# A change to a kernel

A Trainium2 kernel in Tile. Each change is traced through the code before it is run; then its result is given, and at the end why.

## The inputs

From the reference program:

~~~python
D_MODEL = 1024
BATCH = 1
SEQ = 512
DEPTH = 2
HEAD_DIM = 64
BLOCK = 128
ROPE_THETA = 10000.0
EPS = 1e-6
FOX_HEADS = 8
DSA_HEADS = 8
IDX_HEADS = 4
IDX_DIM = 64
DSA_TOPK_MAX = 256
RET_HEADS = 8
SWA_Q_HEADS = 8
SWA_KV_HEADS = 2
SWA_WINDOW = 128
N_BRANCH = 4
BRANCH_WIDTH = 8 * HEAD_DIM
D_FF = 2816
CONV_WIDTH = 3
COL_SIZES = (
    FOX_HEADS * HEAD_DIM, FOX_HEADS * HEAD_DIM, FOX_HEADS * HEAD_DIM, FOX_HEADS,
    DSA_HEADS * HEAD_DIM, HEAD_DIM, HEAD_DIM, IDX_HEADS * IDX_DIM, IDX_DIM, IDX_HEADS,
    RET_HEADS * HEAD_DIM, RET_HEADS * HEAD_DIM, RET_HEADS * HEAD_DIM, RET_HEADS * HEAD_DIM,
    SWA_Q_HEADS * HEAD_DIM, SWA_KV_HEADS * HEAD_DIM, SWA_KV_HEADS * HEAD_DIM,
    N_BRANCH * D_MODEL,
)
N_IN = sum(COL_SIZES)
DEPTH_2 = 1
GRID_W = 64
CTX_LEN = 256
MIX_W = D_MODEL
F_GROUPS = 4
F_DIM = D_MODEL // 8
FOURIER_W = F_GROUPS * F_DIM
GDN_HEADS = 4
GDN_DK = D_MODEL // 8
GDN_DV = D_MODEL // 8
QK_W = GDN_HEADS * GDN_DK
V_W = GDN_HEADS * GDN_DV
def setup_inputs(seed=0):
    out = dict(first_inputs(seed))
    for name, value in second_inputs(seed + 1).items():
        if name != "x":
            out[name + "_2"] = value
    return out
def setup_inputs(seed=0):
    import zlib
    import numpy as np
    out = dict(_drawn_inputs(seed))
    spreads = {}
    factors = {'ret_norm': 4.931,
     'attn_sinks': 35.136,
     'conv_b': 4.493,
     'ctx_2': 4.5,
     'c_ctx_2': 8.0,
     'g_gdn_2': 2.889,
     'forget_bias': 34.28,
     'ffn_norm': 3.412}
    for name, (base, spread) in spreads.items():
        noise = np.random.default_rng([zlib.crc32(name.encode()), seed]).standard_normal(out[name].shape)
        drawn = base * np.exp(spread * noise) if base else spread * noise
        out[name] = __import__('jax').numpy.asarray(drawn.astype(out[name].dtype))
    for name, factor in factors.items():
        out[name] = (out[name] * factor).astype(out[name].dtype)
    return out
~~~

## The kernel

This version passes the check below. Parts that the changes do not touch are left out, as marked.

~~~python
import math
import numpy as np
import concourse.bacc as bacc
import concourse.bass as bass
import concourse.tile as tile
from concourse import mybir
from concourse.bass_utils import run_bass_kernel_spmd
F32 = mybir.dt.float32
FR = mybir.dt.float32r
BF = mybir.dt.bfloat16
I32 = mybir.dt.int32
AF = mybir.ActivationFunctionType
OP = mybir.AluOpType
AX = mybir.AxisListType
PSUM = bass.MemoryType.PSUM
S = 512
D = 1024
KT = 8
NL = 2
NFF = 22
LC = 256
EPS = 1e-6
# ... lines 23 to 26 left out
def _cols_in():
    sizes = (512, 512, 512, 8, 512, 64, 64, 256, 64, 4, 512, 512, 512, 512, 512, 128, 128, 4096)
    names = "qA kA vA fA qB kB vB qI kI wI qC kC vC gC qD kD vD gates".split()
    off, at = {}, 0
# ... lines 31 to 48 left out
def pack(inp):
# ... lines 50 to 52 left out
    A = {}
# ... lines 54 to 91 left out
    A["w2z"] = _tm(w2, np.arange(2048, 2560), 256)
# ... lines 93 to 148 left out
class Prog:
    def __init__(self, tc, A, O):
        self.tc, self.nc, self.A, self.O = tc, tc.nc, A, O
# ... lines 152 to 157 left out
    def tmp(self, shape, name="tmp"):
        return self.wk.tile(shape, F32, name=name, tag="tmp", bufs=6)
# ... lines 160 to 165 left out
        raw = self.wp.tile([128, CW], F32, name="raw", tag="raw", bufs=self.wb[0])
        self.nc.sync.dma_start(raw[:, :n], src)
        return raw
    def wload(self, src, n, into=None):
        nc, wp = self.nc, self.wp
        raw = self.ahead.pop(0) if self.ahead else self.wraw(src, n)
        hi, lo = into or (wp.tile([128, CW], FR, name=nm, tag=nm, bufs=self.wb[1]) for nm in ("whi", "wlo"))
# ... lines 173 to 186 left out
    def product(self, ps, W, H):
        n = len(W)
        for k in range(n):
            self.mm3(ps, W[k], H[k], k == 0, k == n - 1)
    def mm3(self, out, a, b, first, last):
        mm = self.nc.tensor.matmul
        mm(out, a[0], b[0], start=first, stop=False)
        mm(out, a[0], b[1], start=False, stop=False)
        mm(out, a[1], b[0], start=False, stop=last)
    def mmtile(self, shape):
        if not self.both:
            return self.pt(shape, "mm", "mm")
        c = self.flip["mm"] = self.flip.get("mm", 0) + 1
        return self.pt(shape, "mm", "mm" if c % 2 else "s")
    def pt(self, shape, name, tag):
        return self.ps.tile(shape, F32, name=name, tag=tag, bufs=self.banks[tag])
    def split(self, hi, lo, src):
        self.nc.scalar.copy(hi, src)
        self.nc.vector.tensor_sub(lo, src, hi)
    def rsqrt(self, v, shape):
        nc, sm = self.nc, self.sm
        it = sm.tile(shape, I32, name="rq_i", tag="rq_i", bufs=2)
        nc.vector.tensor_scalar(it, v.bitcast(I32), 1, None, op0=OP.logical_shift_right)
        y = sm.tile(shape, F32, name="rq_y", tag="rq_y", bufs=4)
        nc.vector.tensor_scalar(y.bitcast(I32), it, -1.0, float(0x5F3759DF), op0=OP.mult, op1=OP.add)
        for _ in range(3):
            t = sm.tile(shape, F32, name="rq_t", tag="rq_t", bufs=4)
            nc.vector.tensor_mul(t, y, y)
            nc.vector.scalar_tensor_tensor(t, t, -0.5, v, op0=OP.mult, op1=OP.mult)
            y2 = sm.tile(shape, F32, name="rq_y", tag="rq_y", bufs=4)
            nc.vector.scalar_tensor_tensor(y2, t, 1.5, y, op0=OP.add, op1=OP.mult)
            y = y2
        return y
    def rms(self, xs, n=S, scale=1.0 / D, bank="t", tmp=None, between=None, late=None):
        nc, sm = self.nc, self.sm
        nb = n // 128
        tmp = tmp or self.tmp
        acc = tmp([128, S], "sqa")
        for i, x in enumerate(xs):
            x = x() if callable(x) else x
            if i == 0:
                nc.scalar.activation(acc[:, :n], x, AF.Square)
            else:
                sq = tmp([128, S], "sq")
                nc.scalar.activation(sq[:, :n], x, AF.Square)
                nc.vector.tensor_add(acc[:, :n], acc[:, :n], sq[:, :n])
        if between:
            between()
        ss = self.pt([128, 4], "ss", bank)
        for j in range(nb):
            nc.tensor.matmul(ss[:, j:j + 1], acc[:, j * 128:(j + 1) * 128], self.ones[:, :1], start=True, stop=True)
        v = sm.tile([128, 4], F32, name="rms_v", tag="rms_v", bufs=2)
        nc.vector.tensor_scalar(v[:, :nb], ss[:, :nb], scale, EPS, op0=OP.mult, op1=OP.add)
        if late:
            late()
        r = self.rsqrt(v[:, :nb], [128, nb])
        bc = self.pt([128, S], "rbc", bank)
        for j in range(nb):
            nc.tensor.transpose(bc[:, j * 128:(j + 1) * 128], r[:, j:j + 1].to_broadcast([128, 128]), self.ident)
# ... lines 246 to 266 stand in the diff
        bc = self.pt([128, HS], "rbc", "t")
        for j in range(2):
            nc.tensor.transpose(bc[:, j * 128:(j + 1) * 128], r[:, j:j + 1].to_broadcast([128, 128]), self.ident)
        return bc
    def rms2(self, xs, gf):
        nc, sm = self.nc, self.sm
        ss = self.pt([128, 2, 4], "ss2", "t")
        acc = [self.tmp([128, S], "sqa") for _ in range(2)]
        for k, x in enumerate(xs):
            for i in range(2):
                kw = {} if i else dict(scale=gf(k))
                if k == 0:
                    nc.scalar.activation(acc[i], x, AF.Square, **kw)
                else:
                    sq = self.tmp([128, S], "sq")
                    nc.scalar.activation(sq, x, AF.Square, **kw)
                    nc.vector.tensor_add(acc[i], acc[i], sq)
        for i in range(2):
            for j in range(4):
                nc.tensor.matmul(ss[:, i, j:j + 1], acc[i][:, j * 128:(j + 1) * 128], self.ones[:, :1],
                                 start=True, stop=True)
        v = sm.tile([128, 2, 4], F32, name="rms_v2", tag="rms_v2", bufs=1)
        nc.vector.tensor_scalar(v, ss, 1.0 / D, None, op0=OP.mult)
        nc.vector.tensor_scalar(v[:, 1, :], v[:, 1, :], EPS, None, op0=OP.add)
        nc.vector.scalar_tensor_tensor(v[:, 0, :], v[:, 1, :], EPS, v[:, 0, :], op0=OP.mult, op1=OP.add)
        u = self.rsqrt(v.rearrange("p a b -> p (a b)"), [128, 8]).rearrange("p (a b) -> p a b", a=2)
        out = []
        for i in range(2):
            bc = self.pt([128, S], "rbc", "t")
            for j in range(4):
                nc.tensor.transpose(bc[:, j * 128:(j + 1) * 128], u[:, i, j:j + 1].to_broadcast([128, 128]),
                                    self.ident)
            out.append(bc)
        return out
    def setup(self, cx):
        nc, A = self.nc, self.A
        enter = cx.enter_context
        self.cp = enter(self.pool("const"))
        self.xp = enter(self.pool("x"))
        self.hp = enter(self.pool("h"))
        self.wp = enter(self.pool("w"))
        self.wk = enter(self.pool("work"))
        self.sm = enter(self.pool("small"))
        self.cols = self.cp.tile(list(A["cols"].shape), F32, name="cols")
        nc.sync.dma_start(self.cols, A["cols"])
        warm = self.sm.tile([128, 1], F32, name="warm")
        nc.vector.memset(warm, 0.0)
        nc.scalar.activation(warm, warm, AF.Square)
        self.xin, self.ahead = [], []
        for k in range(KT):
            if k in (2, 5):
                o = 512 * (k // 4)
                self.ahead.append(self.wraw(A["wfm"][0][0][:, o:o + 512], 512))
            t = self.xp.tile([128, S], F32, name="x", tag="x", bufs=8)
            nc.sync.dma_start(t, A["xT"][:, k, :])
            self.xin.append(t)
        tri = self.const(self.cp, "tri", [128, 4, 128], A["tri"])
        self.ident, self.ones, self.triu, self.tril = (tri[:, i, :] for i in range(4))
    def setup_late(self):
        nc, A = self.nc, self.A
        pool = self.c1
        self.rows2 = self.const(self.cp, "rows2", [128, 144], A["rows2"].to_broadcast([128, 144]))
# ... lines 329 to 340 left out
    def gain_split(self, xs, gcol):
        nc = self.nc
        H = []
        for k in range(KT):
            hi, lo = self.htiles(k)
            nc.scalar.activation(hi, xs[k], AF.Copy, scale=gcol(k))
            nc.vector.scalar_tensor_tensor(lo, xs[k], gcol(k), hi, op0=OP.mult, op1=OP.subtract)
            H.append((hi, lo))
        return H
    def rms_row(self, xs, bank="t", tmp=None, between=None, late=None):
        bc, r = self.rms(xs, bank=bank, tmp=tmp, between=between, late=late)
# ... lines 352 to 356 left out
    def proj(self, H, src, n=S, W=None):
        ps = self.mmtile([128, n])
        self.product(ps, W or self.blocks(src, KT), H)
        return ps
    def proj_tm(self, H, src, width, evict):
        W = self.blocks(src, KT, width, 2)
        for j in range(4):
            tok = slice(j * 128, (j + 1) * 128)
            ps = self.mmtile([128, width])
            self.product(ps, [(a[:, tok], b[:, tok]) for a, b in H], W)
            evict(j, ps)
    def proj_tm2(self, H, src, width, evict):
        self.both = True
        ps = [self.mmtile([128, width]) for _ in range(4)]
# ... lines 371 to 382 left out
    def roped(self, out, ps, scale=1.0, copies=(), eng=None):
        nc, wk = self.nc, self.wk
        z, sh = (self.ap_.tile([128, S], F32, name="rz", tag="ropes", bufs=4) for _ in range(2))
        if scale == 1.0:
            nc.scalar.copy(z, ps)
        else:
            nc.scalar.activation(z, ps, AF.Copy, scale=scale)
# ... lines 390 to 411 left out
    def attn_head(self, h, score, add, diag, v, Y, Pt=None):
        nc, sm = self.nc, self.sm
# ... lines 414 to 418 left out
        for qb in (3, 2, 1, 0):
# ... lines 420 to 426 left out
            nc.vector.tensor_tensor_reduce(P[:, :n], s[:, :n], add(qb, n), -1.0, 3e38, op0=OP.add, op1=OP.min,
                                           accum_out=nm)
            nc.scalar.activation(P[:, :n], P[:, :n], AF.Exp, bias=nm, scale=-1.0,
                                 accum_out=self.sums[:, qb, i:i + 1])
            Ps[qb] = P
        if i:
# ... lines 433 to 435 left out
            nc.gpsimd.tensor_copy(rx, rs.rearrange("p a b -> p (a b)")[:, :, None].to_broadcast([128, 8, 64]))
        yp = self.pt([128, S], "yp", "y")
        for b in range(4):
# ... lines 439 to 443 left out
            hi, lo = (self.wk.tile([128, S], FR, name="PT", tag="tmp", bufs=6) for _ in range(2))
            self.split(hi[:, :w], lo[:, :w], pt[:, :w])
# ... lines 446 to 454 left out
        if i:
# ... lines 456 to 460 left out
            self.split(Y[0][:, h // 2, :], Y[1][:, h // 2, :], y)
# ... lines 462 to 467 left out
    def ysplit(self, Y, sel, ysb_blocks):
# ... lines 469 to 472 left out
        self.split(sel(Y[0]), sel(Y[1]), pt)
    def ytile(self):
        return (self.ap_.tile([128, 4, S], FR, name="yhi", tag="b8", bufs=8),
                self.ap_.tile([128, 4, S], FR, name="ylo", tag="b8", bufs=8))
    def layer(self, l, xs):
        nc, wk, sm, ps, A = self.nc, self.wk, self.sm, self.ps, self.A
# ... lines 479 to 484 left out
        H = self.gain_split(xs, lambda k: cols[:, c0 + k:c0 + k + 1])
        first = [self.proj(H, wfm[0], W=W), self.proj(H, wfm[1])]
        def evict(j, p):
            self.evicted = nc.scalar.activation(vM[:, j, :], p, AF.Copy, scale=rc[:, j:j + 1])
        vM = cx.tile([128, 4, 196], F32, name="vM", tag="vM", bufs=1)
        values = self.proj_tm2(H, A["wtM"][l][0], 196, evict)
        row, rc = self.rms_row(xs, between=lambda: first.append(self.proj(H, wfm[2])), late=lambda: next(values))
# ... lines 492 to 497 left out
        rows = self.const(cx, "rows", [128, 528], A["rows"][:, l * 528:(l + 1) * 528].to_broadcast([128, 528]))
# ... lines 499 to 502 left out
        qI = cx.tile([128, 4, S], FR, name="qI", tag="b8", bufs=8)
# ... lines 504 to 508 left out
        kB = [cx.tile([128, S], FR, name="kB", tag=f"kB{i}", bufs=1) for i in range(2)]
        kf = self.side([128, S], "kf")
        kI = [cx.tile([128, S], FR, name="kI", tag="kI", bufs=1), cx.tile([128, S], FR, name="kI", tag="ysb", bufs=2)]
# ... lines 512 to 515 left out
        next(values, None)
        with self.tc.issue_after(self.evicted.ins):
            self.split(kI[0], kI[1], ki)
            self.split(kB[0], kB[1], kf)
        self.lo_dve = False
        vB = cx.tile([128, 4, 2, 64], FR, name="vB", tag="vB", bufs=1)
        self.split(vB[:, :, 0, :], vB[:, :, 1, :], vM[:, :, 0:64])
# ... lines 523 to 526 left out
        v = [cx.tile([128, 4, 4, 2, 64], FR, name="vA", tag="b8", bufs=8) for _ in range(2)]
        lf = sm.tile([128, 4, 8], F32, name="lf", tag="lf", bufs=1)
        def eva(j, p, i):
            p4 = p[:, :256].rearrange("p (h e) -> p h e", h=4)
            nc.scalar.activation(v[i][:, j, :, 0, :], p4, AF.Copy, scale=rc[:, j:j + 1])
# ... lines 532 to 534 left out
        for i in range(2):
            self.proj_tm(H, A["wtA"][l][i], 260, lambda j, p: eva(j, p, i))
        M = [None]
        for qb in range(1, 4):
            n = (qb + 1) * 128
            acc = cx.tile([128, n], F32, name=f"M{qb}", tag=f"M{qb}", bufs=1)
            M.append(acc)
            for h in range(4):
# ... lines 543 to 546 left out
                if h == 0:
                    nc.vector.tensor_scalar(acc, t[:, :n], wI[:, qb, 0:1], 0.0, op0=OP.mult, op1=OP.add)
                else:
                    nc.vector.scalar_tensor_tensor(acc, t[:, :n], wI[:, qb, h:h + 1], acc, op0=OP.mult, op1=OP.add)
            nc.gpsimd.affine_select(acc[:, n - 128:], acc[:, n - 128:], pattern=[[-1, 128]],
# ... lines 552 to 562 left out
        nc.vector.tensor_add(lf, lf, fb[:, None, :].to_broadcast([128, 4, 8]))
        ex = sm.tile([128, 4, 8], F32, name="lfe", tag="lfe", bufs=1)
        nc.scalar.activation(ex, lf, AF.Abs)
        nc.scalar.activation(ex, ex, AF.Exp, scale=-1.0)
# ... lines 567 to 570 left out
        before = sm.tile([128, 4, 8], F32, name="lfb", tag="lfe", bufs=1)
# ... lines 572 to 576 left out
        nc.tensor.matmul(fp, self.ones, before, start=False, stop=True)
# ... lines 578 to 581 left out
        Y = self.ytile()
        for h in range(8):
            pb = (h % 2) * 64
            fbp = self.pt([128, S], "fbp", "t")
            for j in range(4):
                nc.tensor.transpose(fbp[:, j * 128:(j + 1) * 128], F[:, j, h:h + 1].to_broadcast([128, 128]),
# ... lines 588 to 593 left out
            self.attn_head(h, score, lambda b, n: nF[:, :n], True,
                           lambda b: v[h // 4][:, b, h % 4].rearrange("p a e -> p (a e)"), Y)
            if h == 1:
                pick(M[3])
        YA = Y
        q = [cx.tile([128, 4, S], FR, name="qB", tag="b8", bufs=8) for _ in range(2)]
        for j in range(4):
            z = self.side([128, S], "zq")
            self.roped(z, self.proj(H, wfm[11 + j]), scale=0.125)
            for i in range(2):
                self.stack(q[j // 2][:, (2 * j + i) % 4], z, i)
        Y = self.ytile()
        merged = [None] * KT
        for h in range(8):
            def score(s, qb, n, stop):
                self.score(s, q[h // 4][:, h % 4, qb * 128:(qb + 1) * 128], [t[:, :n] for t in kB], stop)
            self.attn_head(h, score, lambda b, n: M[b] if b else self.maskf, False,
                           lambda b: vB[:, b].rearrange("p a e -> p (a e)"), Y,
                           cx.tile([128, 4, S], F32, name="PB", tag="b8", bufs=8))
            self.merge(l, 0, H, YA, merged, (h,))
        YB = Y
# ... lines 615 to 620 left out
        for j in range(4):
            self.roped(k[:, j, :], self.proj(H, wfm[19 + j]), scale=0.125)
        v = cx.tile([128, 4, 512], F32, name="vC", tag="b8", bufs=8)
        gc = cx.tile([128, 4, 512], F32, name="gC", tag="b8", bufs=8)
        for i in range(4):
            def ev(j, p, i=i):
                o = slice((i % 2) * 256, (i % 2 + 1) * 256)
                if i < 2:
                    nc.scalar.activation(v[:, j, o], p, AF.Copy, scale=rc[:, j:j + 1])
                else:
                    g = self.side([128, 256], "gg")
                    nc.scalar.activation(g, p, AF.Copy, scale=rc[:, j:j + 1])
                    t = self.side([128, 256], "gt")
                    nc.scalar.activation(t, g, AF.Tanh, scale=0.5)
                    nc.vector.scalar_tensor_tensor(t, t, 1.0, g, op0=OP.add, op1=OP.mult)
                    nc.gpsimd.tensor_mul(gc[:, j, o], t, rn[:, o])
            self.proj_tm(H, A["wtC"][l][i], 256, ev)
# ... lines 638 to 640 left out
        q = [cx.tile([128, 4, S], FR, name="qD", tag="b8", bufs=8) for _ in range(2)]
        for j in range(4):
            z = self.side([128, S], "zq")
            self.roped(z, self.proj(H, wfm[23 + j]), scale=0.125)
            for g in range(2):
                self.stack(q[g][:, j], z, g)
        kD = [[cx.tile([128, S], FR, name="kD", tag=t, bufs=1) for t in ts] for ts in (("kI", "M2"), ("M3", "vB"))]
# ... lines 648 to 658 left out
        for k_ in range(KT):
            if k_ % 4 == 0:
                m = self.ytile()
            MS.append((m[0][:, k_ % 4, :], m[1][:, k_ % 4, :]))
            self.split(*MS[-1], merged[k_])
        xn = []
        for d in range(KT):
# ... lines 666 to 669 left out
            xn.append(x)
        return xn
    def merge(self, l, n, H, Y, merged, ds=range(KT)):
        nc, A = self.nc, self.A
        YY = [(Y[0][:, k, :], Y[1][:, k, :]) for k in range(4)]
        for d in ds:
# ... lines 676 to 678 left out
            nc.scalar.activation(t, t, AF.Tanh, scale=0.5)
            b = self.mmtile([128, S])
# ... lines 681 to 688 left out
    def retention(self, q, k, v, gc, Y):
        nc, wk, sm, ps = self.nc, self.wk, self.sm, self.ps
# ... lines 691 to 695 left out
        for c in range(4):
            tok = slice(c * 128, (c + 1) * 128)
            AT = []
            for g in range(2):
# ... lines 700 to 705 left out
                AT.append(a)
# ... lines 707 to 717 left out
            if c < 3:
# ... lines 719 to 723 left out
                nc.vector.tensor_mul(kz, kt, self.zeta[:, :, None].to_broadcast([128, 8, 64]))
# ... lines 725 to 728 left out
                for s in range(2):
# ... lines 730 to 733 left out
                    else:
                        nc.vector.tensor_mul(new, Rb[(c - 1) % 2][o, :, s, :], self.gam[o, :, None].to_broadcast([64, 4, 64]))
                        nc.vector.tensor_add(new, new, rp[o, :, s, :])
            if len(turn) == 2:
                turn.pop(0)()
            mu = sm.tile([128, 8], F32, name="mu", tag="mu", bufs=2)
            nc.vector.tensor_reduce(mu, yp, axis=AX.X, op=OP.add)
            nc.vector.tensor_scalar(mu, mu, 1.0 / 64, None, op0=OP.mult)
            yc = self.tmp([128, 8, 64], "yc")
            nc.vector.tensor_sub(yc, yp, mu[:, :, None].to_broadcast([128, 8, 64]))
            sq = self.tmp([128, 8, 64], "sqC")
            nc.scalar.activation(sq, yc, AF.Square)
            vr = sm.tile([128, 8], F32, name="vr", tag="vr", bufs=2)
            nc.vector.tensor_reduce(vr, sq, axis=AX.X, op=OP.add)
            nc.vector.tensor_scalar(vr, vr, 1.0 / 64, EPS, op0=OP.mult, op1=OP.add)
            rs = self.rsqrt(vr, [128, 8])
            nc.vector.tensor_mul(yc, yc, rs[:, :, None].to_broadcast([128, 8, 64]))
# ... lines 751 to 753 left out
            turn.append(lambda tok=tok, ysb=ysb: self.ysplit(Y, lambda y: y[:, :, tok], lambda b: ysb[:, b, :]))
        return turn
    def window(self, q, kD, vM, sink, Y):
        nc, wk, sm, ps = self.nc, self.wk, self.sm, self.ps
        nsk = sm.tile([128, 8], F32, name="nsk", tag="nsk", bufs=1)
        nc.vector.tensor_scalar(nsk, sink, -1.0, None, op0=OP.mult)
        for p in range(4):
# ... lines 761 to 765 left out
            for qb in range(4):
# ... lines 767 to 774 left out
                nc.vector.tensor_reduce(nm[:, qb, :], s[:, :, :W], axis=AX.X, op=OP.max, negate=True)
                nc.vector.tensor_tensor(nm[:, qb, :], nm[:, qb, :], nsk[:, 2 * p:2 * p + 2], op=OP.min)
                P = self.tmp([128, 2, 256], "PD")
                for i in range(2):
                    nc.scalar.activation(P[:, i, :W], s[:, i, :W], AF.Exp, bias=nm[:, qb, i:i + 1],
                                         accum_out=sums[:, qb, i:i + 1])
# ... lines 781 to 792 left out
            nc.vector.tensor_add(es, nm, sink[:, None, 2 * p:2 * p + 2].to_broadcast([128, 4, 2]))
# ... lines 794 to 797 left out
            nc.vector.tensor_mul(ysb.rearrange("p a (b c) -> p a b c", b=2), yp,
                                 es[:, :, :, None].to_broadcast([128, 4, 2, 64]))
            self.ysplit(Y, lambda y: y[:, p, :], lambda b: ysb[:, b, :])
    def ffn(self, l, xs, beside={}):
        nc, wk, A = self.nc, self.wk, self.A
        c0 = 16 * l
        cols = self.cols
        H = self.gain_split(xs, lambda k: cols[:, c0 + 8 + k:c0 + 9 + k])
        row, _ = self.rms_row(xs, tmp=self.side)
# ... lines 807 to 809 left out
        def conv(i):
# ... lines 811 to 815 left out
            nc.scalar.activation(c, p, AF.Identity, bias=ccol[:, cb + i:cb + i + 1], scale=w(2))
# ... lines 817 to 822 left out
        for gn, ahead in ((8, 2), (7, 2), (7, 0)) if l else ((8, 2), (8, 6), (6, 0)):
            for i in range(g0 + len(Hd), g0 + gn + ahead):
# ... lines 825 to 828 left out
                if ada:
                    with self.tc.issue_after(self.last.ins):
                        ada.pop(0)()
                t = self.yp.tile([128, S], F32, name="ft", tag="ft", bufs=2)
                nc.scalar.activation(t, a, AF.Tanh, scale=0.5)
                nc.vector.scalar_tensor_tensor(t, t, 1.0, a, op0=OP.add, op1=OP.mult)
                nc.vector.tensor_mul(t, t, b)
                hi = self.yp.tile([128, S], FR, name="fhi", tag="fhi", bufs=nb)
                lo = self.yp.tile([128, S], FR, name="flo", tag="flo", bufs=nb)
                self.split(hi, lo, t)
                Hd.append((hi, lo))
            for d in range(KT):
                p = self.mmtile([128, S])
                self.product(p, self.blocks(A["wdn"][l][d][:, g0 * 128:(g0 + gn) * 128], gn), Hd[:gn])
                done = nc.vector.scalar_tensor_tensor(xs[d], p, 0.5, xs[d], op0=OP.mult, op1=OP.add)
                if ada:
                    with self.tc.issue_after(done.ins):
                        for _ in range(min(2 if g0 + gn < NFF else 4, len(ada))):
                            ada.pop(0)()
# ... lines 848 to 850 left out
    def ada_steps(self):
# ... lines 852 to 854 left out
        raw = [None]
        def silu():
            nc.scalar.dma_start(c.rearrange("p a b -> p (a b)"), self.A["cin"].to_broadcast([128, 2 * D]))
            nc.scalar.activation(t, c, AF.Tanh, scale=0.5)
            nc.vector.scalar_tensor_tensor(t, t, 1.0, c, op0=OP.add, op1=OP.mult)
            nc.vector.tensor_scalar(t, t, 0.5, None, op0=OP.mult)
        def row(i, who):
# ... lines 862 to 865 left out
            nc.vector.tensor_tensor_reduce(out, raw[0], t[:, who, :], 1.0, 0.0, op0=OP.mult, op1=OP.add,
                                           accum_out=self.mod[:, who, i:i + 1])
# ... lines 868 to 881 left out
    def norm_mod(self, xs, bc, n, a, b, tiles):
        nc = self.nc
        H = []
        for k in range(KT):
# ... lines 886 to 891 left out
            H.append((hi, lo))
        return H
    def htiles(self, k):
        if k % 4 == 0:
            self.hcur = self.hquad()
        return self.hcur[0][:, k % 4, :], self.hcur[1][:, k % 4, :]
    def hquad(self):
        return (self.hp.tile([128, 4, S], FR, name="hhi", tag="hhi", bufs=2),
                self.hp.tile([128, 4, S], FR, name="hlo", tag="hlo", bufs=2))
    def conv3(self, ps, n, ch, tmp):
# ... lines 902 to 904 left out
        nc.scalar.activation(c, ps, AF.Copy, scale=w(1))
# ... lines 906 to 908 left out
        nc.scalar.activation(t, c, AF.Tanh, scale=0.5)
        return c, t
    def gdn_k(self, G, H, n, between=None):
        nc, ps, sm = self.nc, self.ps, self.sm
        nch = n // 128
        G.ktm = G.pool.tile([128, nch, 4, 128], F32, name="ktm" + G.nm, tag=G.tags["b"][0], bufs=G.tags["b"][1])
        G.kT = G.pool.tile([128, 4, n], F32, name="kT" + G.nm, tag=G.tags["b"][0], bufs=G.tags["b"][1])
        kk = G.pool.tile([128, 4, n], F32, name="k2", tag=G.tags["k2"][0], bufs=G.tags["k2"][1])
        ss = self.pt([128, nch, 4], "kss", "t")
        for h in range(4):
            if between:
                next(between, None)
# ... lines 921 to 923 left out
            sq = self.tmp([128, n], "ksq")
            nc.scalar.activation(sq, k2, AF.Square)
            for b in range(nch):
                nc.tensor.matmul(ss[:, b, h:h + 1], sq[:, b * 128:(b + 1) * 128], self.ones[:, :1],
                                 start=True, stop=True)
        v = sm.tile([128, nch, 4], F32, name="kv", tag="kv", bufs=2)
        nc.vector.tensor_scalar(v, ss, 0.25, EPS, op0=OP.mult, op1=OP.add)
        r = self.rsqrt(v.rearrange("p a b -> p (a b)"), [128, nch * 4])
        rk = sm.tile([128, nch, 4], F32, name="rk", tag="rk", bufs=2)
        nc.vector.tensor_scalar(rk.rearrange("p a b -> p (a b)"), r, 0.5, None, op0=OP.mult)
        for b in range(nch):
# ... lines 935 to 938 left out
            nc.vector.tensor_mul(G.ktm[:, b], pt, rk[:, b, :, None].to_broadcast([128, 4, 128]))
# ... lines 940 to 943 left out
    def gdn_v(self, G, H, n):
        nc, ps = self.nc, self.ps
        nch = n // 128
        G.vtm = G.pool.tile([128, nch, 4, 128], F32, name="vtm" + G.nm, tag=G.tags["b"][0], bufs=G.tags["b"][1])
        vs = []
        late = 2 if n < S else 1
        tmp = self.tmp if n < S else self.side
        for h in range(4 + late):
            if h < 4:
                c, t = self.conv3(self.proj(H, self.A["w2fm"][4 + h], n), n, 8 + h, tmp)
                nc.vector.scalar_tensor_tensor(c, t, 1.0, c, op0=OP.add, op1=OP.mult)
                vs.append(c)
            if h >= late:
# ... lines 957 to 959 left out
                nc.scalar.activation(G.vtm[:, :, h - late, :], pt, AF.Copy, scale=0.5)
    def gdn_q(self, G, H, n):
        nc, ps, sm = self.nc, self.ps, self.sm
        nch = n // 128
        G.qT = G.pool.tile([128, 4, n], F32, name="qT" + G.nm, tag=G.tags["b"][0], bufs=G.tags["b"][1])
# ... lines 965 to 967 left out
    def gdn_qnorm(self, G, n):
        nc, ps, sm = self.nc, self.ps, self.sm
        nch = n // 128
        v = sm.tile([128, nch, 4], F32, name="qv", tag="qv", bufs=1)
        ss = self.pt([128, nch, 4], "qss", "mm")
        for h in range(4):
            sq = self.side([128, n], "qsq")
            nc.scalar.activation(sq, G.qT[:, h, :], AF.Square)
            for b in range(nch):
                nc.tensor.matmul(ss[:, b, h:h + 1], sq[:, b * 128:(b + 1) * 128], self.ones[:, :1],
                                 start=True, stop=True)
        nc.vector.tensor_scalar(v, ss, 0.25, EPS, op0=OP.mult, op1=OP.add)
        r = self.rsqrt(v.rearrange("p a b -> p (a b)"), [128, nch * 4])
        G.rq = G.pool.tile([128, nch, 4], F32, name="rq" + G.nm)
        nc.vector.tensor_scalar(G.rq.rearrange("p a b -> p (a b)"), r, 0.5 * 128 ** -0.5, None, op0=OP.mult)
    def gdn_gates(self, G, H, n):
        nc, ps = self.nc, self.ps
        nch = n // 128
        pa = self.mmtile([16, n])
# ... lines 987 to 996 left out
        G.beta = T("beta")
        nc.scalar.activation(G.beta, ab[:, :, 0:8], AF.Tanh, scale=0.5)
        nc.vector.tensor_scalar(G.beta, G.beta, 1.0, 0.5, op0=OP.add, op1=OP.mult)
        g, e = T("g"), T("ge")
        bb = lambda a: a[:, None, :].to_broadcast([128, nch, 8])
        nc.vector.tensor_add(g, ab[:, :, 8:16], bb(self.dtb))
        nc.scalar.activation(e, g, AF.Abs)
        nc.scalar.activation(e, e, AF.Exp, scale=-1.0)
# ... lines 1005 to 1012 left out
        G.gc, G.negc, G.egc, G.edl, G.egl = T("gc"), T("ngc"), T("egc"), T("edl"), T("egl")
        nc.vector.tensor_copy(G.gc, cp[:, 0])
        G.mgc = g
# ... lines 1016 to 1021 left out
    def gdn_a(self, G, cs):
        nc = self.nc
        for c in cs:
# ... lines 1025 to 1030 left out
            a = G.pool.tile([128, 2, 4, 128], F32, name="A", tag=G.tags["A"][0], bufs=G.tags["A"][1])
            for dr in range(2):
                gr = self.pt([128, 4, 128], "gr", "t")
                for h in range(4):
                    nc.tensor.transpose(gr[:, h, :], G.gc[:, c, 4 * dr + h:4 * dr + h + 1].to_broadcast([128, 128]),
# ... lines 1036 to 1039 left out
                nc.scalar.activation(E, E, AF.Exp, scale=-1.0)
# ... lines 1041 to 1044 left out
                if "attn" in G.tags:
                    tri = self.tril if dr else self.triu
                    nc.gpsimd.tensor_mul(E, E, tri[:, None, :].to_broadcast([128, 4, 128]))
            G.a[c] = a
    def gdn_inv(self, G, cs, own=None):
        nc = self.nc
        *_, Us = self.tinv(G, [G.a[c] for c in cs], own)
        self.gdn_beta(G, cs, Us)
    def gdn_beta(self, G, cs, Us):
        nc = self.nc
        for c, U in zip(cs, Us):
            b4 = G.beta[:, c, :].rearrange("p (d h) -> p d h", d=2)
            for dr in range(2):
                nc.gpsimd.tensor_mul(U[:, dr], U[:, dr], b4[:, dr, :, None].to_broadcast([128, 4, 128]))
# ... lines 1059 to 1067 left out
    def tinv(self, G, As, own):
# ... lines 1069 to 1074 left out
        else:
            ac, tc_ = (G.pool.tile(sh, F32, name=nm, tag=nm + G.nm, bufs=1) for nm in ("ac", "tc"))
            step = lambda j: G.pool.tile(sh, F32, name="sb", tag="sb" + G.nm, bufs=2)
            Xs_ = lambda i: tl("X", [128, 2, 4, 64])
        for i, a in enumerate(As):
# ... lines 1080 to 1085 left out
            for dr in range(2):
                for f in range(2):
                    nc.vector.tensor_mul(t[:, f, dr], a32[:, dr, :, 16 * (f ^ dr):16 * (f ^ dr) + 16],
                                         self.sub_m[:, dr, f, None, :].to_broadcast([128, 4, 16]))
            nc.vector.tensor_add(ac[:, :, i], t[:, 0], t[:, 1])
        nc.vector.tensor_copy(tc_.rearrange("p d n h c -> p d (n h) c"),
                              self.sub_1[:, :, None, :].to_broadcast([128, 2, 4 * n, 16]))
        for j in range(15):
# ... lines 1094 to 1100 left out
            (nc.gpsimd if own else nc.vector).tensor_mul(f(b), f(b), f(ac)[:, :, j:j + 1].to_broadcast([128, 8 * n, 16]))
            nc.vector.tensor_add(tc_, tc_, b)
        Ts, Us = [], []
        for i in range(n):
            if own:
                T = [self.tmp([128, 4, 128], "T") for _ in range(2)]
# ... lines 1107 to 1109 left out
            for dr in range(2):
                src = tc_[:, dr, i] if dr == 0 else tc_[:, dr, i][:, :, ::-1]
                nc.vector.tensor_mul(T[dr].rearrange("p h (m c) -> p h m c", c=16),
                                     src[:, :, None, :].to_broadcast([128, 4, 8, 16]),
                                     self.sub_b[:, None, :, None].to_broadcast([128, 4, 8, 16]))
            Ts.append(T)
# ... lines 1116 to 1123 left out
        for i in range(n):
            U = tl("U", [128, 2, 4, 128])
            Us.append(U)
            turn(both(U), Ts[i])
        for lv in range(2):
# ... lines 1129 to 1132 left out
            for i, (a, U) in enumerate(zip(As, Us)):
# ... lines 1134 to 1138 left out
                X = Xs_(i)
                nc.vector.tensor_mul(X, xp, self.lvl[:, :, lv, None, :].to_broadcast([128, 2, 4, 64]))
                Xs.append(X)
            for T, U, X in zip(Ts, Us, Xs):
                up = self.pt([128, 2, 4, 64], "up", "s")
                for dr in range(2):
                    for h in range(4):
                        nc.tensor.matmul(up[:, dr, h, :], T[dr][:, h, :], X[:, dr, h, :], start=True, stop=True)
# ... lines 1147 to 1152 left out
        for i, (a, T, U) in enumerate(zip(As, Ts, Us)):
            X = Xs_(i)
            for dr in range(2):
# ... lines 1156 to 1159 left out
                nc.scalar.copy(X[t, dr], xp[t])
                up = self.pt([128, 4, 64], "up6", "s")
                for h in range(4):
                    nc.tensor.matmul(up[t, h, :], T[dr][t, h, t], X[t, dr, h, :], start=True, stop=True)
                nc.vector.tensor_scalar(U[t, dr, :, f], up[t], -1.0, None, op0=OP.mult)
        yield Us
    def gdn_step(self, G, c, dr, S0, first):
# ... lines 1167 to 1183 left out
        nc.vector.tensor_mul(vd, vp, G.edl[:, c, o:o + 4, None].to_broadcast([128, 4, 128]))
# ... lines 1185 to 1206 left out
        S1 = G.spool.tile([128, 4, 128], F32, name="S", tag="S", bufs=4)
# ... lines 1208 to 1213 left out
    def ctx_part(self, spool, mp):
# ... lines 1215 to 1218 left out
        tags["X"] = ("X", 2)
        G = NS(nm="c", pool=mp, spool=spool, qT=None, U={}, a={}, attn={}, tags=tags)
        def load(k):
            t = self.tmp([128, LC], "xc")
            nc.sync.dma_start(t, self.A["ctxT"][:, k, :])
            return t
        bc, _ = self.rms([lambda k=k: load(k) for k in range(KT)], LC)
        hq = [[mp.tile([128, 4, LC], FR, name="hc", tag="c4", bufs=8) for _ in range(2)] for _ in range(2)]
        H = self.norm_mod([lambda k=k: load(k) for k in range(KT)], bc, LC, self.modc[:, 1, :], self.mod[:, 1, 0:8],
                          lambda k: (hq[k // 4][0][:, k % 4, :], hq[k // 4][1][:, k % 4, :]))
        yield
        self.gdn_k(G, H, LC, self.gdn_gates(G, H, LC))
        self.gdn_v(G, H, LC)
        yield
        st = self.st = [None, None]
        inv = []
        for c in range(2):
            self.gdn_a(G, (c,))
            inv.append(self.tinv(G, [G.a[c]], None))
            next(inv[c])
            yield
        for c in range(2):
            self.gdn_beta(G, (c,), next(inv[c]))
            yield
        for i in range(2):
            for dr in range(2):
                st[dr] = self.gdn_step(G, (1 - i) if dr else i, dr, st[dr], False)
            yield
    def mixer(self, xs, st, spool, mp):
        from types import SimpleNamespace as NS
        nc, ps, sm, A = self.nc, self.ps, self.sm, self.A
        cols, c2 = self.cols, self.c2
        gf = lambda k: cols[:, c2 + k:c2 + k + 1]
        r12, r1 = self.rms2(xs, gf)
        m = sm.tile([128, 8], F32, name="gfa", tag="gfa", bufs=1)
        nc.vector.tensor_mul(m, self.modc[:, 0, :], cols[:, c2:c2 + 8])
        H = self.norm_mod(xs, r12, S, m, self.mod[:, 0, 0:8], self.htiles)
        for k in range(KT):
            nc.vector.scalar_tensor_tensor(xs[k], xs[k], gf(k), r1, op0=OP.mult, op1=OP.mult)
        for k in range(KT):
            self.dbg(f"x2_{k}", xs[k])
        self.spill(2, xs)
        tags = {"b": ("b8", 4), "k2": ("b8", 4), "A": ("A", 4), "T": ("T", 2), "U": ("U", 4), "X": ("X", 2),
                "attn": ("attn", 4)}
        G = NS(nm="x", pool=mp, spool=spool, U={}, a={}, attn={}, tags=tags)
        self.gdn_k(G, H, S, self.gdn_gates(G, H, S))
        own = [self.xp.tile([128, 2, 256], F32, name="own", tag="x", bufs=8) for _ in range(4)]
        for t in own:
            nc.gpsimd.memset(t[:, 0, :1], 0.0)
        self.gdn_a(G, (0, 3, 1, 2))
        self.gdn_q(G, H, S)
        self.gdn_inv(G, (0, 3))
        self.gdn_inv(G, (1, 2), own)
        self.lo_pool = True
        us = [self.xp.tile([128, S], F32, name="u", tag="x", bufs=8) for _ in range(4)]
        for g in range(4):
            nc.scalar.copy(us[g], self.proj(H, A["w2fm"][12 + g], S))
        self.lo_pool = False
        for c in (0, 3, 1, 2):
            self.gdn_attn(G, c)
        self.gdn_v(G, H, S)
        G.o = [None] * 4
        wf = self.side([128, 4, 128], "wf")
# ... lines 1282 to 1299 stand in the diff
            zs += [z[:, 0, :], z[:, 1, :]]
        def ev(j, p, i):
# ... lines 1302 to 1329 stand in the diff
            for i in range(2):
                o = slice(c * 128, (c + 1) * 128)
                self.split(yd[i][:, :, o], yd[2 + i][:, :, o], pt[:, 2 * i:2 * i + 2, :])
# ... lines 1333 to 1353 stand in the diff
                p = self.mmtile([128, 258])
                for b in range(4):
                    self.mm3(p[:, :256] if i else p, (Vh[:, b, i, :], Vl[:, b, i, :]), (th[:, b, o], tl[:, b, o]),
                             b == 0, b == 3)
# ... lines 1358 to 1363 stand in the diff
            nc.vector.tensor_add(yf[:, 511:256:-1], PQ[0][:, 1:256], q[:, 1:256])
            self.split(Yf[0][:, g, :], Yf[1][:, g, :], yf)
        return [(Yf[0][:, g, :], Yf[1][:, g, :]) for g in range(4)]
    def post(self, ys, xs, col, scale):
        nc, n = self.nc, ys[0].shape[-1]
        bc = self.rms_half(ys, scale)
        for d in range(KT):
            nc.vector.scalar_tensor_tensor(ys[d], ys[d], col[:, d:d + 1], bc[:, :n], op0=OP.mult, op1=OP.mult)
            (nc.vector if d % 2 else nc.gpsimd).tensor_add(xs[d], xs[d], ys[d])
    def halves(self):
        return [slice(h * HS, (h + 1) * HS) for h in range(2)]
    def hhalf(self):
        return [t.rearrange("p a b -> p (a b)").rearrange("p (k n) -> p k n", n=HS) for t in self.hquad()]
    def out_mix(self, Y, mp):
        nc, A = self.nc, self.A
        ys, xs, H = [], [], []
        Wd, Wu = [], []
        for d in range(0, KT, 2):
            Wd += self.keep([A["w2o"][d + i][:, S:] for i in range(2)], mp, "b8")
        for k in range(KT):
            x = self.xp.tile([128, S], F32, name="x", tag="x", bufs=8)
            nc.sync.dma_start(x, self.xspill[2][:, k, :])
            xs.append(x)
        for h, tok in enumerate(self.halves()):
            for d in range(KT):
                p = self.mmtile([128, HS])
                self.product(p, self.blocks(A["w2o"][d][:, :S], 4) + Wd[d], [(a[:, tok], b[:, tok]) for a, b in Y])
                if h == 0 and d % 2 == 0:
                    t = mp.tile([128, 2, S], F32, name="ymix", tag="U", bufs=4)
                    ys += [t[:, 0, :], t[:, 1, :]]
                nc.scalar.copy(ys[d][:, tok], p)
                if h == 1 and d < 3:
                    w = self.keep([A["w2up"][d][:, i * S:(i + 1) * S] for i in range(2)], mp, "AAT"[d])
                    Wu.append(w[0] + w[1])
            xh = [x[:, tok] for x in xs]
            self.post([y[:, tok] for y in ys], xh, self.modc[:, 2, :], 1.0 / D)
            bc = self.rms_half(xh)
            hi, lo = self.hhalf()
            H.append(self.norm_mod(xh, bc, HS, self.modc[:, 3, :], self.mod[:, 0, 24:32],
                                   lambda k: (hi[:, k, :], lo[:, k, :])))
        Wu += [self.blocks(A["w2up"][d], KT) for d in range(3, NFIRST)]
        first = [self.mmtile([128, S]) for _ in range(NFIRST)]
        for Hh, tok in zip(H, self.halves()):
            for W, p in zip(Wu, first):
                self.product(p[:, tok], W, Hh)
        return xs, H, first
    def keep(self, srcs, mp, tag):
        w = []
        while len(w) < 4:
            t = mp.tile([128, 4 if tag == "b8" else 2, S], FR, name="wkeep", tag=tag, bufs=2 if tag == "T" else 4)
            w += [t[:, i, :] for i in range(t.shape[1])]
        out = []
        for i, src in enumerate(srcs):
            hi, lo = w[2 * i:2 * i + 2]
            self.wload(src, S, (hi, lo))
            out.append([(hi[:, j * 128:(j + 1) * 128], lo[:, j * 128:(j + 1) * 128]) for j in range(4)])
        return out
    def ffn2(self, xs, H, first):
        nc, A, cols = self.nc, self.A, self.cols
        ccol = self.const(self.yp, "cdwc", [128, 9 * NFF], A["cdwc"], nc.scalar)
        ys = [self.yp.tile([128, S], F32, name="y2", tag="y2", bufs=8) for _ in range(KT)]
        def up(i):
# ... lines 1426 to 1428 left out
            p = self.mmtile([128, S])
# ... lines 1430 to 1433 left out
        for gn, ahead in ((9, 1), (9, 4), (4, 0)):
            for i in range(len(Hd) and g0 + len(Hd), min(g0 + gn + ahead, NFF)):
# ... lines 1436 to 1440 left out
                nc.scalar.activation(c, p, AF.Copy, scale=w(1, 1))
# ... lines 1442 to 1454 left out
                nc.scalar.activation(t, cf, AF.Tanh, scale=0.5)
                nc.vector.scalar_tensor_tensor(t, t, 1.0, cf, op0=OP.add, op1=OP.mult)
                nc.vector.tensor_mul(t, t, v)
                hi = self.yp.tile([128, S], FR, name="fhi", tag="fhi", bufs=14)
                lo = self.yp.tile([128, S], FR, name="flo", tag="flo", bufs=14)
                self.split(hi, lo, t)
                Hd.append((hi, lo))
            last = g0 + gn == NFF
            for tok in self.halves() if last else [slice(0, S)]:
                for d in range(KT):
                    p = self.mmtile([128, S])[:, tok]
# ... lines 1466 to 1477 left out
    def late_block(self, xs, cx):
        nc, A = self.nc, self.A
        with self.pool("b2c") as bc_, self.pool("b2s") as spool:
# ... lines 1481 to 1490 left out
            with self.pool("ps2", space=PSUM) as self.ps, self.pool("ffn1") as self.yp, self.pool("b2ctx") as mp:
                self.banks = {"mm": 3, "s": 3, "t": 2}
                part = self.ctx_part(spool, mp)
# ... lines 1494 to 1500 left out
            with self.pool("b2mix") as mp:
                Y = self.mixer(xs, st, spool, mp)
                xs, H, first = self.out_mix(Y, mp)
# ... lines 1504 to 1510 left out
def build(tc, A, O):
    from contextlib import ExitStack
    nc = tc.nc
    with ExitStack() as cx:
# ... lines 1515 to 1521 left out
        with P.pool("ps1", space=PSUM) as P.ps, P.pool("c1") as P.c1:
            P.banks = {"mm": 3, "s": 2, "t": 2, "y": 1}
            for l in range(NL):
                with P.pool(f"attn{l}") as P.ap_:
                    xs = P.layer(l, xs)
                for k in range(KT):
                    P.dbg(f"xa{l}_{k}", xs[k])
                if l + 1 < NL:
# ... lines 1530 to 1532 left out
                    for k in range(KT):
                        P.dbg(f"xf{l}_{k}", xs[k])
# ... lines 1535 to 1537 left out
    A = pack(inputs)
# ... lines 1539 to 1546 left out
~~~

## The check

Each version is built for the chip and then run in the instruction-level simulator with its race detector on. The run must end, and the outputs must be finite and agree with the reference within bounds. A version can fail by a data race, a semaphore race, a deadlock, NaN or inf, wrong values, a read of memory that it has not written, or a refusal by the build. The simulator fills memory that was never written with NaN and refuses most reads of bytes that still belong to an earlier tile. Tile gives a tile its slot at its first write; tiles of one tag take their slots in the order in which the code first writes them, while other ready work may be reordered; a deadlock over slots is found when the kernel is built.

## Change 1, to the kernel above

~~~diff
--- before.py
+++ after.py
@@ -246,21 +246,19 @@
         return bc, r
     def rms_half(self, xs, scale=1.0 / D):
         nc, sm = self.nc, self.sm
-        acc = [None] * 2
+        acc = [None] * 4
         for k, x in enumerate(xs):
-            i = int(k in (1, 3, 5))
-            add = (nc.gpsimd if i else nc.vector).tensor_add
             sq = self.tmp([128, HS], "sq")
             nc.scalar.activation(sq, x, AF.Square)
-            if k > 1:
-                add(acc[i], acc[i], sq)
+            if 1 < k < 6:
+                nc.vector.tensor_add(acc[k % 2], acc[k % 2], sq)
             else:
-                acc[i] = sq
+                acc[k % 4] = sq
         ss = self.pt([128, 2], "ss", "t")
         for j in range(2):
-            for i in range(2):
+            for i in range(4):
                 nc.tensor.matmul(ss[:, j:j + 1], acc[i][:, j * 128:(j + 1) * 128], self.ones[:, :1],
-                                 start=i == 0, stop=i == 1)
+                                 start=i == 0, stop=i == 3)
         v = sm.tile([128, 2], F32, name="rms_v", tag="rms_v", bufs=2)
         nc.vector.tensor_scalar(v, ss, scale, EPS, op0=OP.mult, op1=OP.add)
         r = self.rsqrt(v, [128, 2])
@@ -1282,18 +1280,36 @@
         nc.scalar.dma_start(wf, A["w2f"])
         dc = self.side([128, 2, 128], "dc")
         nc.scalar.dma_start(dc, A["dftc"])
-        Mg = mp.tile([128, 2, 4, 128], F32, name="Mg", tag="A", bufs=4)
+        Mg = [mp.tile([128, 4, 128], F32, name="Mg", tag="X", bufs=2) for _ in range(2)]
         for i in range(2):
             p = self.mmtile([128, 4, 128])
             nc.tensor.matmul(p, dc[:, i, :], wf, start=True, stop=True)
-            nc.scalar.activation(Mg[:, i], p, AF.Copy, scale=1.0 / 256)
+            nc.scalar.activation(Mg[i], p, AF.Copy, scale=1.0 / 256)
+        fs = {}
+        def norms(cs):
+            ms = sm.tile([128, 2, 4], F32, name="oms", tag="oms", bufs=2)
+            for i, c in enumerate(cs):
+                sq = self.tmp([128, 4, 128], "osq")
+                for h in range(4):
+                    nc.scalar.activation(sq[:, h, :], G.o[c][:, h, :], AF.Square, scale=G.rq[:, c, h:h + 1],
+                                         accum_out=ms[:, i, h:h + 1])
+            v = sm.tile([128, 8], F32, name="ov", tag="ov", bufs=2)
+            nc.vector.tensor_scalar(v, ms.rearrange("p a b -> p (a b)"), 1.0 / 128, EPS, op0=OP.mult, op1=OP.add)
+            r = self.rsqrt(v, [128, 8])
+            f = sm.tile([128, 2, 4], F32, name="of", tag="of", bufs=2)
+            for i, c in enumerate(cs):
+                nc.vector.scalar_tensor_tensor(f[:, i], r[:, 4 * i:4 * i + 4], 0.5, G.rq[:, c, :], op0=OP.mult, op1=OP.mult)
+                fs[c] = f[:, i]
         for i in range(4):
             for dr in range(2):
                 c = (3 - i) if dr else i
                 if i < 2:
                     G.o[c] = self.xp.tile([128, 4, 128], F32, name="osum", tag="x", bufs=8)
                 st[dr] = self.gdn_step(G, c, dr, st[dr], i < 2)
-        self.gdn_qnorm(G, S)
+            if i == 1:
+                self.gdn_qnorm(G, S)
+            if i > 1:
+                norms((1, 2) if i == 2 else (0, 3))
         zs = []
         for i in range(2):
             z = mp.tile([128, 2, S], F32, name="zs", tag="T", bufs=2)
@@ -1302,28 +1318,18 @@
             t = self.side([128, 256], "zt")
             nc.scalar.activation(t, p, AF.Tanh, scale=0.5)
             nc.vector.scalar_tensor_tensor(zs[j][:, i * 256:i * 256 + 256], t, 1.0, p, op0=OP.add, op1=OP.mult)
-        Y = self.fourier(us, Mg, mp, lambda: [self.proj_tm(H, A["w2z"][i], 256, lambda j, p: ev(j, p, i))
-                                          for i in range(2)])
+        self.proj_tm(H, A["w2z"][0], 256, lambda j, p: ev(j, p, 0))
+        Y = self.fourier(us, Mg, mp, lambda: self.proj_tm(H, A["w2z"][1], 256, lambda j, p: ev(j, p, 1)))
         gg = self.rows2[:, 16:144]
-        for j in range(4):
+        for j in (1, 2, 0, 3):
             z4 = zs[j].rearrange("p (h e) -> p h e", h=4)
             nc.gpsimd.tensor_mul(z4, z4, gg[:, None, :].to_broadcast([128, 4, 128]))
         yd = [mp.tile([128, 2, S], FR, name="Yd", tag="attn", bufs=4) for _ in range(4)]
         Yd = [[t[:, i, :] for t in yd[2 * j:2 * j + 2] for i in range(2)] for j in range(2)]
-        for c in (1, 0, 2, 3):
-            sq = self.tmp([128, 4, 128], "osq")
-            ms = sm.tile([128, 4], F32, name="oms", tag="oms", bufs=2)
-            for h in range(4):
-                nc.scalar.activation(sq[:, h, :], G.o[c][:, h, :], AF.Square, scale=G.rq[:, c, h:h + 1],
-                                     accum_out=ms[:, h:h + 1])
-            v = sm.tile([128, 4], F32, name="ov", tag="ov", bufs=2)
-            nc.vector.tensor_scalar(v, ms, 1.0 / 128, EPS, op0=OP.mult, op1=OP.add)
-            r = self.rsqrt(v, [128, 4])
-            f = sm.tile([128, 4], F32, name="of", tag="of", bufs=2)
-            nc.vector.scalar_tensor_tensor(f, r, 0.5, G.rq[:, c, :], op0=OP.mult, op1=OP.mult)
+        for c in (1, 2, 0, 3):
             y = self.tmp([128, 4, 128], "oy")
-            nc.vector.tensor_mul(y, G.o[c], f[:, :, None].to_broadcast([128, 4, 128]))
-            nc.gpsimd.tensor_mul(y, y, zs[c].rearrange("p (h e) -> p h e", h=4))
+            nc.vector.tensor_mul(y, G.o[c], fs[c][:, :, None].to_broadcast([128, 4, 128]))
+            nc.vector.tensor_mul(y, y, zs[c].rearrange("p (h e) -> p h e", h=4))
             pt = self.pt([128, 4, 128], "yt", "t")
             for b in range(4):
                 nc.tensor.transpose(pt[:, b, :], y[:, b, :], self.ident)
@@ -1333,21 +1339,25 @@
         return Y + list(zip(*Yd))
     def fourier(self, us, Mg, mp, between):
         nc, ps, A = self.nc, self.ps, self.A
-        between()
         self.both = True
         th, tl = self.hquad()
         for b in range(4):
             raw = self.wraw(A["dftl"][b], S)
             nc.scalar.copy(th[:, b, :], raw[:, :S])
             nc.gpsimd.tensor_sub(tl[:, b, :], raw[:, :S], th[:, b, :])
-        Yf = self.hquad()
-        for g in range(4):
+        def values(g):
             Vh, Vl = (mp.tile([128, 4, 2, 128], FR, name="V", tag="A", bufs=4) for _ in range(2))
             for b in range(4):
                 p = self.mmtile([128, 2, 128])
                 for i in range(2):
-                    nc.tensor.matmul(p[:, i, :], us[g][:, b * 128:(b + 1) * 128], Mg[:, i, g, :], start=True, stop=True)
+                    nc.tensor.matmul(p[:, i, :], us[g][:, b * 128:(b + 1) * 128], Mg[i][:, g, :], start=True, stop=True)
                 self.split(Vh[:, b], Vl[:, b], p)
+            return Vh, Vl
+        V = [values(0), values(1)]
+        between()
+        Yf = self.hquad()
+        for g in range(4):
+            Vh, Vl = V.pop(0)
             PQ = []
             for i in range(2):
                 o = slice(256, 512) if i else slice(0, 258)
@@ -1358,6 +1368,8 @@
                 PQ.append(p)
             q = self.side([128, 256], "fq")
             nc.scalar.copy(q, PQ[1][:, :256])
+            if g < 2:
+                V.append(values(g + 2))
             yf = self.side([128, S], "yf")
             nc.scalar.copy(yf[:, 0:257:256], PQ[0][:, 0:257:256])
             nc.vector.tensor_sub(yf[:, 1:256], PQ[0][:, 1:256], q[:, 1:256])
~~~

### Trace

**Step 1. Inventory.**
- `rms_half`: `acc` has four entries, all adds go to VectorE, and `ss` sums four matmuls per column. It touches tag `tmp` (6) and bank tag `t`.
- `Mg`: one `A` tile becomes two `X` tiles (bufs 2) of `[128, 4, 128]`.
- `norms(cs)`: new. It touches tags `oms`, `ov` and `of` (2 each), `tmp` and `rq_*`, and reads `G.o` and `G.rq`. `gdn_qnorm` moves to after trip i == 1.
- `w2z[0]` is projected before `fourier`, and `w2z[1]` inside it through `between()`.
- The final loops run in order (1, 2, 0, 3). The second multiply goes to VectorE.
- `fourier`: `between()` moves from before `self.hquad()` to after the `th`/`tl` fill and `values(0)`, `values(1)`. `values(g + 2)` is issued inside the loop (tag `A`, 4).

**Step 2. `rms_half`.** k=0 sets `acc[0]` and k=1 sets `acc[1]`. k=2..5 add into entries 0, 1, 0, 1. k=6 gives 6 % 4 = 2 and k=7 gives 3. All eight squares are counted once. At the end four `tmp` slots are live, below six, and the slots of k=2..5 free after their adds. Column j=0 runs i=0..3 with start at i=0 and stop at i=3, then j=1 begins. The second start clears the bank's written bits, as the Trainium skill's PSUM page states, but column 0 is finished by then and its data stays. The sum is right.

**Step 3. `Mg`.** Each tile is 4·128·4 = 2048 bytes. The X tile of `tinv`, `[128, 2, 4, 64]`, is also 2048 bytes, so the tag does not grow. Both inversions precede `Mg`, and their X tiles have been read by then. Could a later X tile starve? `gdn_step`'s temporaries are left out (1167 to 1206), so no finding rests on them. The writer `nc.scalar.activation(Mg[i], p, ...)` and the reader `Mg[i][:, g, :]` agree in shape.

**Step 4. `norms`.** The scan writes c = i forward and c = 3 − i backward. Trip 0 creates chunks 0 and 3, trip 1 creates 1 and 2, trip 2 completes 2 and 1, and trip 3 completes 3 and 0. `norms((1, 2))` after trip 2 and `norms((0, 3))` after trip 3 therefore read finished sums. `G.rq` is written by `gdn_qnorm` after trip 1, before either. `ms[:, i, h:h + 1]` covers all eight columns before `v` reads them. Two `of` tiles stay live in two slots and no third is asked for. The values match the old formula.

**Step 5. `zs` and the final loop.** `w2z[0]` fills columns 0:256 and `between()` fills 256:512. `gg` and the `y` loop come after `fourier`, so both halves are written. `fs[c]` is `[128, 4]` and broadcasts to `[128, 4, 128]`. VectorE may take two SBUF inputs, here full-partition tiles starting in one quadrant.

**Step 6. Tag `A` in `fourier`.** `values(0)` and `values(1)` take four slots of 4 KiB. At g=0, PQ reads V0, then `values(2)` needs two slots, which V0's last matmuls free. At g=1 `values(3)` takes V1's slots. g=2 and g=3 only pop. This is why `Mg` left `A`. During `values(g + 2)` only `PQ[0]` is held, while `PQ[1]` frees at the copy to `q`. The tags `mm` and `s` keep room for the alternating tiles.

**Step 7. Tags `hhi`/`hlo`.** `H = self.norm_mod(xs, r12, S, ..., self.htiles)` calls `hquad()` at k=0 and k=4. `bufs=2` means H fills both slots of both tags. The last readers of H are the projections of `w2z`. Before, `between()` ran both before `th, tl = self.hquad()`, so a slot could free. Now `nc.scalar.copy(th[:, b, :], raw[:, :S])` asks for a third `hhi` tile while `w2z[1]` has yet to read all eight H entries. Each quad is read in each of the four `self.product(...)` calls of `proj_tm`. The first write of `th` must therefore wait for matmuls that come later in the code.

**Step 8. Can those later matmuls go ahead?** `values(0)` and `values(1)` read only `us` and `Mg`, and their slots are free, so they do not block. The matmuls of `w2z[1]` need weights through `wload`, which calls `self.wraw` for tag `raw` with `bufs=self.wb[0]`. The four trips over b have each taken a raw tile:
- b=0: raw r0 is loaded; its readers are the copy to `th` and the subtraction to `tl`, both waiting for H's slot.
- b=1, b=2, b=3: r1, r2 and r3 are loaded and held by the same wait.
- `w2z[1]`: width 256 at two k-blocks per load over KT=8 gives four loads, the first being the fifth raw tile.

Tiles of one tag are first written in code order, so the fifth cannot pass the four before it.

**Step 9. The cycle.** With `wb[0]` of four or fewer, the fifth raw waits for one of the dft raws. That raw waits for the copy into `th`, which waits for the release of an H quad. The release waits for the `w2z[1]` matmuls, which wait for the fifth raw. Reordering does not break this, since every edge is a slot or a data dependency, and within tag `raw` the first writes keep code order. With five or more slots, the fifth raw circulates and the projection finishes.

**Step 10. How large is `wb[0]`?** Its assignment is left out. Printed tags at this point are large: h 32 KiB, b8 32, x 16, A, U and attn 16 each, tmp 12, T 8, S 8, X 4, plus side, const and the `ac`/`tc`/`sb` tiles. `proj_tm` keeps four hi/lo pairs, so at least 16 KiB goes to `whi`/`wlo`. Little is left for a deep `raw` ring at about 2 KiB each, which makes four or fewer the likelier case. No total can be formed, so this is a leaning and no proof.

**Step 11. Weighing.** The arithmetic, the norm timing and the `A` ring close on printed lines. The riskiest change is taking `hquad()` while H is still to be read by `between()`, with four raw tiles queued ahead of the weights. The forecast is that the build finds a slot deadlock. If the raw ring has at least five slots, the version should pass, for no wrong value was found.

Verdict before the run: it deadlocks (chance of passing: 36 in 100).

### Result

The version deadlocked.

~~~text
DeadlockException: Deadlock detected!
Tile hhi_23854 (needed by I-23858, InstTensorCopy from kernel.py::1346) is waiting for a slot of tag 'hhi' (without tag= or offset=, a tile's tag is its name) of pool 'h' (bufs=2); all of that tag's slots are held by hhi_21469, hhi_21487.
Tile raw_23868 (needed by I-23869, InstDMACopy from kernel.py::167) is waiting for a slot of tag 'raw' (without tag= or offset=, a tile's tag is its name) of pool 'w' (bufs=3); all of that tag's slots are held by raw_23856, raw_23860, raw_23864.
Tile x_24338 (needed by I-24339, InstDMACopy from kernel.py::1397) is waiting for a slot of tag 'x' (without tag= or offset=, a tile's tag is its name) of pool 'x' (bufs=8); all of that tag's slots are held by u_22835, u_22836, x_24326, x_24328, x_24330, x_24332, x_24334, x_24336.
If the tiles on a line above must be live at the same time, raise bufs= for their tag or give some of them another tag.
  line 1554, in kernel: with tile.TileContext(nc) as tc:
~~~

## Trying a fix

Steps 7 to 9 found this cycle: hhi_23854 is `th`, waiting behind H's hhi_21469 and hhi_21487; raw_23868, likely the first `w2z[1]` weight, waits behind three dft raws, with bufs=3. The repair must finish `between()` before `th`, `tl` and their raws are requested.

~~~diff
--- before.py
+++ after.py
@@ -1341,9 +1341,4 @@
         nc, ps, A = self.nc, self.ps, self.A
         self.both = True
-        th, tl = self.hquad()
-        for b in range(4):
-            raw = self.wraw(A["dftl"][b], S)
-            nc.scalar.copy(th[:, b, :], raw[:, :S])
-            nc.gpsimd.tensor_sub(tl[:, b, :], raw[:, :S], th[:, b, :])
         def values(g):
             Vh, Vl = (mp.tile([128, 4, 2, 128], FR, name="V", tag="A", bufs=4) for _ in range(2))
@@ -1356,4 +1351,9 @@
         V = [values(0), values(1)]
         between()
+        th, tl = self.hquad()
+        for b in range(4):
+            raw = self.wraw(A["dftl"][b], S)
+            nc.scalar.copy(th[:, b, :], raw[:, :S])
+            nc.gpsimd.tensor_sub(tl[:, b, :], raw[:, :S], th[:, b, :])
         Yf = self.hquad()
         for g in range(4):
~~~

The `w2z[1]` weights now precede the dft raws, so H's last reads need neither `th` nor a dft raw. `th`/`tl` and `Yf` then take the two freed quads. `values(0)` and `values(1)` still precede the projection and fill four `A` slots without reading `th`. No tile or space is added. The remaining risk is a fault hidden in left-out scan or bank lines, notably the `X` tag, which the message does not list. Chance of passing: 87 in 100.

The patched version passed the check.

The pass confirms that the patch cures the cycle without a further fault in the check; the patched version was not run on a chip. The cause misread `raw_23868`: four dft raws precede the weights and "bufs=3", so it is the load for b=3. The word "must" was too strict: a raw ring of five or more slots, or another tag for these tiles, could also break the cycle; neither was tested. The patch gives up filling `th`/`tl` before `w2z[1]`. Calling `between()` before the fill, with `values(0)` and `values(1)` left after it, is another place, which was not tested.

## Why change 1 failed

Two rules decide the case: a tile gets its slot at its first write, and tiles of one tag are first written in code order. A full tag therefore cannot be asked for ahead of its holder's last reads when those reads need weights whose `raw` slots can be freed only after that request is met.

The kernel before change 1 was protected by `between()` standing first in `fourier`, so that all projections from `H` came before the fill.

On a chip. The build stops while the instructions are being ordered, so no program exists and nothing reaches a chip.

The trace in hindsight. The forecast was right and by the true cause. Steps 7 to 9 decided it.

Step 8 is false in "The four trips over b have each taken a raw tile" and in "b=1, b=2, b=3: r1, r2 and r3 are loaded and held": with three slots, r0, r1 and r2 hold them, and the fourth dft raw already waits. The cycle stands unchanged.

Step 10 leaned on the left-out `self.wb` and a partial space sum; the message settles it at three, inside the step's "four or fewer". The trace did not foresee the knock-on wait on tag `x`. Its clearances of `rms_half`, `norms` and the `A` ring fit the patched version, which keeps those lines and passed. It named no second fault, and the run showed none.

To carry over. When a callback that holds the last reads of a tile is moved below a request for the same full tag, check whether those reads also need a slot of another tag whose earlier tiles wait for that request, as the dft `raw` tiles did here.
